# A change to a kernel

A Trainium2 kernel in Tile. Each change is traced through the code before it is run; then its result is given, and at the end why.

## The inputs

From the reference program:

~~~python
D_MODEL = 1024
BATCH = 1
SEQ = 2048
DEPTH = 1
LRU_W = 256
LRU_BLOCKS = 4
LRU_BLOCK_W = LRU_W // LRU_BLOCKS
LRU_C = 8.0
CONV_W = 4
MLSTM_HEADS = 4
MLSTM_HEAD_DIM = 64
MLSTM_W = MLSTM_HEADS * MLSTM_HEAD_DIM
MLSTM_CHUNK = 64
SB_HEADS = 4
SB_HEAD_DIM = 64
SB_W = SB_HEADS * SB_HEAD_DIM
SB_BLOCK = 128
FF = ((8 * D_MODEL // 3 + 255) // 256) * 256
EPS = 1e-6
SPLIT_SIZES = (LRU_W, LRU_W, 2 * MLSTM_W, MLSTM_W, MLSTM_W, MLSTM_HEADS, MLSTM_HEADS,
               SB_W, SB_W, SB_W, D_MODEL, D_MODEL, D_MODEL)
IN_COLS = sum(SPLIT_SIZES)
kernel_name = "hybrid_rglru_mlstm_stickbreaking_block"
_drawn_inputs = setup_inputs
def setup_inputs(seed: int = 0) -> dict:
    key = jax.random.key(seed)
    ks = jax.random.split(key, 24)
    f32 = jnp.float32
    D = D_MODEL
    def nrm(k, shape, fan_in):
        return jax.random.normal(k, shape, f32) * (fan_in ** -0.5)
    a0 = jax.random.uniform(ks[8], (DEPTH, LRU_W), f32, 0.9, 0.999)
    s0 = a0 ** (1.0 / LRU_C)
    lru_lambda = jnp.log(s0) - jnp.log1p(-s0)
    fg_b = (jnp.linspace(3.0, 6.0, MLSTM_HEADS, dtype=f32)[None, :]
            + 0.1 * jax.random.normal(ks[11], (DEPTH, MLSTM_HEADS), f32))
    return {
        "x": jax.random.normal(ks[0], (BATCH, SEQ, D), f32),
        "norm_mix_g": 1.0 + 0.02 * jax.random.normal(ks[1], (DEPTH, D), f32),
        "w_in": nrm(ks[2], (DEPTH, D, IN_COLS), D),
        "conv_lru_w": nrm(ks[3], (DEPTH, CONV_W, LRU_W), CONV_W),
        "lru_wa": nrm(ks[4], (DEPTH, LRU_BLOCKS, LRU_BLOCK_W, LRU_BLOCK_W), LRU_BLOCK_W),
        "lru_ba": 0.02 * jax.random.normal(ks[5], (DEPTH, LRU_W), f32),
        "lru_wx": nrm(ks[6], (DEPTH, LRU_BLOCKS, LRU_BLOCK_W, LRU_BLOCK_W), LRU_BLOCK_W),
        "lru_bx": 0.02 * jax.random.normal(ks[7], (DEPTH, LRU_W), f32),
        "lru_lambda": lru_lambda,
        "conv_mlstm_w": nrm(ks[9], (DEPTH, CONV_W, 2 * MLSTM_W), CONV_W),
        "mlstm_ig_b": 0.1 * jax.random.normal(ks[10], (DEPTH, MLSTM_HEADS), f32),
        "mlstm_fg_b": fg_b,
        "w_out_lru": nrm(ks[12], (DEPTH, LRU_W, D), LRU_W),
        "w_out_mlstm": nrm(ks[13], (DEPTH, MLSTM_W, D), MLSTM_W),
        "w_out_sb": nrm(ks[14], (DEPTH, SB_W, D), SB_W),
        "w_o": nrm(ks[15], (DEPTH, D, D), D),
        "norm_ffn_g": 1.0 + 0.02 * jax.random.normal(ks[16], (DEPTH, D), f32),
        "w_ffn_in": nrm(ks[17], (DEPTH, D, 2 * FF), D),
        "w_ffn_out": nrm(ks[18], (DEPTH, FF, D), FF),
        "final_norm_g": 1.0 + 0.02 * jax.random.normal(ks[19], (D,), f32),
    }
def setup_inputs(seed=0):
    import zlib
    import numpy as np
    out = dict(_drawn_inputs(seed))
    spreads = {}
    factors = {'norm_mix_g': 4.175,
     'lru_ba': 8.0,
     'lru_bx': 8.0,
     'mlstm_ig_b': 134.801,
     'norm_ffn_g': 4.13,
     'final_norm_g': 22.714}
    for name, (base, spread) in spreads.items():
        noise = np.random.default_rng([zlib.crc32(name.encode()), seed]).standard_normal(out[name].shape)
        drawn = base * np.exp(spread * noise) if base else spread * noise
        out[name] = __import__('jax').numpy.asarray(drawn.astype(out[name].dtype))
    for name, factor in factors.items():
        out[name] = (out[name] * factor).astype(out[name].dtype)
    return out
~~~

## The kernel

This version passes the check below. Parts that the changes do not touch are left out, as marked.

~~~python
from contextlib import ExitStack, nullcontext
from functools import partial
import concourse.bass as bass
import concourse.tile as tile
from concourse import mybir
from concourse.masks import make_identity
F32 = mybir.dt.float32
FR = mybir.dt.float32r
F16 = mybir.dt.float16
BF = mybir.dt.bfloat16
I32 = mybir.dt.int32
AF = mybir.ActivationFunctionType
ALU = mybir.AluOpType
PSUM = bass.MemoryType.PSUM
DRAM = bass.MemoryType.DRAM
P = 128
T = 2048
CH = 512
NCH = T // CH
NB = CH // P
KT = 8
FF = 2816
NFT = FF // P
NPAIR = NFT // 2
# ... lines 25 to 27 left out
T3, B11, B21, B22, T1, T2, T4 = range(7)
WCOL = 1056
class Trunk:
    def __init__(self, ctx, tc, ins, out):
        self.ctx, self.tc, self.nc = ctx, tc, tc.nc
        self.I = ins
# ... lines 34 to 38 left out
    def setup(self):
        nc = self.nc
        cp = self.cp = self.pool("const", 1)
        self.ps = self.pool("ps", 1, space=PSUM)
        dr = self.pool("dram", 1, space=DRAM)
# ... lines 44 to 49 left out
        self.nhalf = cp.tile([P, NB], F32, name="nhalf")
        nc.vector.memset(self.nhalf, -0.5)
        self.dR = dr.tile([NCH, P, CH], F32, name="dR")
        self.dQ = dr.tile([2, 2, P, T], F32, name="dQ")
        self.dK = dr.tile([2, 2, P, T], F32, name="dK")
# ... lines 55 to 61 stand in the diff
        self.dA = dr.tile([2, NPAIR, P, 7, 2, CH], F16, name="dA")
        self.dX2 = dr.tile([KT, 2, P, CH], F32, name="dX2")
        self.rs1 = [cp.tile([P, NB], F32, name=f"rs1{c}") for c in range(NCH)]
        self.rs2 = [cp.tile([P, NB], F32, name=f"rs2{c}") for c in range(NCH)]
        nc.scalar.activation(self.rs1[0], self.nhalf, AF.Square)
    def first_constants(self):
        self.g1 = self.cp.tile([P, KT], F32, name="g_mix")
        self.nc.sync.dma_start(self.g1, self.I["g_mix"])
    def constants(self):
        nc, cp = self.nc, self.mp
        def const(name, shape, cp=cp):
            t = cp.tile(shape, F32, name=name)
            nc.sync.dma_start(t, self.I[name])
# ... lines 75 to 83 left out
        nc.sync.dma_start(self.bif, self.I["bif"].to_broadcast([P, 8]))
        self.bd = {}
        for nm in ("wa", "wx"):
            for j in range(2):
                t = self.mp.tile([P, P], F32, name=f"bd{nm}{j}")
                nc.vector.memset(t, 0.0)
                for u in range(2):
                    nc.sync.dma_start(
                        t[64 * u : 64 * u + 64, 64 * u : 64 * u + 64], self.I[nm][2 * j + u]
# ... lines 93 to 117 left out
        V.scalar_tensor_tensor(p, p, 1.0, y, op0=ALU.add, op1=ALU.mult)
        V.tensor_scalar(out, p, 2.0, None, op0=ALU.mult)
    AM = 0.5
    NH = 10
# ... lines 122 to 128 stand in the diff
    RP = "ss"
    MT = "zs"
    WL = 0.0
    WG = 0.0
    phase = "S"
    WH = 0.0
    HL = 0.5
    NA = 0.0
# ... lines 137 to 144 stand in the diff
    def first(self, on):
        return self.tc.high_priority(self.HO) if on else nullcontext()
    def turn(self, key, share):
        n = self.turns.get(key, 0)
        self.turns[key] = n + 1
        return int((n + 1) * share) > int(n * share)
    def hi(self, dst, src, eng):
        nc = self.nc
        if eng == "A":
            nc.scalar.activation(dst, src, AF.Copy)
        elif eng == "V":
# ... lines 156 to 158 left out
    def split(self, hi, lo, src, eng, pool=False):
        self.hi(hi, src, eng)
        (self.nc.gpsimd if pool else self.nc.vector).tensor_tensor(lo, src, hi.bitcast(F32), op=ALU.subtract)
    def weights(self, src, ncol):
# ... lines 163 to 166 left out
        with self.first(self.HP & 1):
            self.nc.sync.dma_start(raw[:, :ncol], src)
            self.split(wh[:, :ncol], wl[:, :ncol], raw[:, :ncol], "P" if self.turn("wh", self.WH if self.phase == "S" else self.WG) else "A",
                       self.turn("wl", self.WL if self.phase == "S" else 0.0))
        return wh, wl
    def dense(self, ps, w, terms, start=True, stop=True):
# ... lines 173 to 179 left out
    def sum_squares(self, pool, xs):
        nc = self.nc
        acc = pool.tile([P, CH], F32, tag="nacc", name="nacc", bufs=1)
        for k in range(KT):
            x = xs(k)
            if k == 0:
                nc.scalar.activation(acc, x, AF.Square)
            else:
                sq = pool.tile([P, CH], F32, tag="h32", name="nsq", bufs=2)
                nc.scalar.activation(sq, x, AF.Square)
                (nc.gpsimd if self.turn("na", self.NA) else nc.vector).tensor_tensor(acc, acc, sq, op=ALU.add)
        return acc
    def rstd(self, pool, acc, tag, bufs, ps="m", copy=True, sqrt=False, ps0=None, rs=None):
        rs = self.rstd_columns(pool, acc, ps0 or ps, sqrt, rs)
        return self.spread(self.diagonals(pool, rs, tag, bufs), pool, tag, bufs, ps, copy)
    def rstd_columns(self, pool, acc, ps0, sqrt=False, rs=None):
        nc, V = self.nc, self.nc.vector
        pss = self.psum(ps0, "pss")
        for b in range(NB):
            nc.tensor.matmul(
                pss[:, b : b + 1], acc[:, b * P : (b + 1) * P], self.ones[:, 0:1], start=True, stop=True
# ... lines 201 to 203 left out
        if sqrt:
            nc.scalar.activation(rs, pss[:, :NB], AF.Sqrt, scale=1.0 / 1024.0, bias=self.eps)
            V.reciprocal(rs, rs)
        else:
            V.tensor_scalar(rs, pss[:, :NB], 1.0 / 1024.0, 1e-6, op0=ALU.mult, op1=ALU.add)
            nc.gpsimd.tensor_tensor(rs, rs, self.nhalf, op=ALU.pow)
        return rs
    def diagonals(self, pool, rs, tag, bufs):
        V = self.nc.vector
        dg = pool.tile([P, NB, P], F32, tag=tag, name="ndg", bufs=bufs)
        for b in range(NB):
            V.tensor_scalar(dg[:, b, :], self.idn, rs[:, b : b + 1], None, op0=ALU.mult)
        return dg
    def spread(self, dg, pool, tag, bufs, ps, copy=False):
        nc = self.nc
        psr = self.psum(ps, "psr")
        for b in range(NB):
            nc.tensor.matmul(psr[:, b * P : (b + 1) * P], self.ones, dg[:, b, :], start=True, stop=True)
        if not copy:
            return psr
        R = pool.tile([P, CH], F32, tag=tag, name="R", bufs=bufs)
        nc.scalar.activation(R, psr, AF.Copy)
        return R
    def make_h(self, pool, src, g, R, dst, ks=range(KT)):
        nc, V = self.nc, self.nc.vector
        hs = []
        for k in ks:
            with self.first(self.HP & 2):
                h32 = pool.tile([P, CH], F32, tag="h32", name="h32", bufs=2)
                V.scalar_tensor_tensor(h32, src(k), g[:, k : k + 1], R, op0=ALU.mult, op1=ALU.mult)
                hh, hl = dst(k)
                self.split(hh, hl, h32, "A", self.turn("hl", self.HL))
            hs.append((hh, hl))
# ... lines 237 to 239 left out
    def x_tile(self, c, k, tag="x", bufs=2):
        x = self.hp.tile([P, CH], F32, tag=tag, name="x", bufs=bufs)
        self.nc.sync.dma_start(x, self.I["xT"][c, k])
        return x
    def h_unscaled(self):
# ... lines 245 to 247 left out
        for k in range(KT):
            if k % 4 == 2:
                self.w0.append(self.weights(self.I["wMV"][k // 4], 1056))
            n = self.NBE
            x = self.ap.tile([P, CH], F32, tag="be" if k < n else "ya", name="x", bufs=n if k < n else 1)
            nc.sync.dma_start(x, self.I["xT"][0, k])
# ... lines 254 to 256 left out
            V.scalar_tensor_tensor(hl, x, g, hh.bitcast(F32), op0=ALU.mult, op1=ALU.subtract)
            xs.append(x)
            hs.append((hh, hl))
        return hs, xs
    def stat(self, c, xs=None):
        p = self.hp
        acc = self.sum_squares(p, lambda k: xs[k] if xs else self.x_tile(c, k))
        R = self.rstd(p, acc, "R", 2, ps="m" if xs else "d", rs=self.rs1[c])
        self.nc.sync.dma_start(self.dR[c], R)
        return R
    def h_of_chunk(self, c):
        p = self.hp
        R = p.tile([P, CH], F32, tag="R", name="R", bufs=2)
        self.nc.sync.dma_start(R, self.dR[c])
        return self.make_h(p, lambda k: self.x_tile(c, k), self.g1, R, lambda k: [p.tile([P, CH], FR, tag="h" + e, name="h" + e, bufs=self.NH) for e in "hl"])
    def S(self, c, hs, at=None):
        nc, V, A = self.nc, self.nc.vector, self.nc.scalar
        I, mp = self.I, self.mp
        st = {}
        R = rs = None
        self.pt = 0
        def psum():
            tag = "d"
            if at and self.pt < self.PT:
                tag = "dzs"[self.pt % 3]
                self.pt += 1
            return self.psum(tag, "psd")
        def scaled(ps):
            if not at:
                return ps
            t = mp.tile([P, CH], F32, tag="cv", name="scl", bufs=1)
            V.tensor_tensor(t, ps, R, op=ALU.mult)
            return t
        def proj(i):
            w = self.weights(I["wS"][i], 1024)
            ps = psum()
            self.dense(ps, w, [(self.wslice(w, k), hs[k]) for k in range(KT)])
            return ps
        def tproj(name, n, per, after=None):
            pss = []
            ws = self.w0 if after else [self.weights(I[name][u], 4 * n) for u in range(2)]
            for b in range(NB):
                ps = psum()
# ... lines 300 to 309 left out
                else:
                    pss.append(ps)
            if after is not None:
                after()
                for b in range(NB):
                    per(b, pss[b])
# ... lines 316 to 319 left out
        def mv(b, ps):
            r = rs[:, b : b + 1] if at else 1.0
            A.activation(vaug[:, b, :, 0:64], ps[:, :256].rearrange("p (h d) -> p h d", h=4), AF.Copy, scale=r)
            V.scalar_tensor_tensor(ifb[:, b, :], ps[:, 256:264], r, self.bif, op0=ALU.mult, op1=ALU.add)
        def first_stat():
            nonlocal R, rs
            R, rs = at()
        tproj("wMV", 264, mv, first_stat if at else None)
        st["vaug"], st["ifb"] = vaug, ifb
        def halo(tag, j, ps):
# ... lines 330 to 334 left out
            if at:
                V.tensor_tensor(x[:, 3:], ps, R, op=ALU.mult)
# ... lines 337 to 429 left out
    def mlstm(self, c, st):
# ... lines 431 to 456 left out
        br = row("sg")
# ... lines 458 to 474 left out
        V.tensor_tensor(Mr, mt[:, 1:], br, op=ALU.subtract)
        dec = row("dec")
        mpv = mt[:, 0:CH].rearrange("p (b t) -> p b t", b=NB)[:, :, 0:1].to_broadcast([4, NB, P])
        V.tensor_tensor(
            dec.rearrange("p (b t) -> p b t", b=NB), mpv, Mr.rearrange("p (b t) -> p b t", b=NB), op=ALU.subtract
        )
        dr = self.dRow[c]
        nc.sync.dma_start(dr[0], Mr)
        nc.sync.dma_start(dr[1], dec)
# ... lines 484 to 491 left out
        nc.sync.dma_start(ex[:, 0 : 4 * CH], dr[0:1].rearrange("o h t -> o (h t)").to_broadcast([P, 4 * CH]))
        for h in range(4):
            us = slice(64 * (h % 2), 64 * (h % 2) + 64)
            ds = slice((4 + h // 2) * CH, (5 + h // 2) * CH)
            nc.sync.dma_start(ex[us, ds], dr[1, h : h + 1, :].to_broadcast([64, CH]))
        V.tensor_scalar(ex[:, 6 * CH :], psg[:, 16:32], -1.0, None, op0=ALU.mult)
        D = ex[:, 0 : 4 * CH].rearrange("p (g t) -> p g t", t=P)
        V.tensor_tensor(
            D, gc.rearrange("p h b -> p (h b)").unsqueeze(2).to_broadcast([P, 16, P]), D, op=ALU.subtract
        )
        nc.gpsimd.affine_select(
            out=D, in_=D, pattern=[[0, 16], [1, P]], compare_op=ALU.is_ge, fill=-1e30, base=0, channel_multiplier=-1
# ... lines 504 to 506 left out
        for p in range(2):
# ... lines 508 to 529 left out
            for b in range(NB):
# ... lines 531 to 535 left out
                states.append(s)
# ... lines 537 to 539 left out
            for u in range(2):
                h = 2 * p + u
                us = slice(64 * u, 64 * u + 64)
                pss = pst("pss")
                for b in range(NB):
                    bs = slice(b * P, (b + 1) * P)
                    PE.matmul(pss[:, bs], k[us, bs], q[us, bs], start=True, stop=True)
                PT = PTs[u]
                V.tensor_tensor(PT, PT, pss.rearrange("p (b t) -> p b t", b=NB), op=ALU.mult)
# ... lines 549 to 564 left out
    def attn(self, c, pairs=(0, 1)):
# ... lines 566 to 568 left out
        for p in pairs:
            y = ap.tile([P, CH], F32, tag="ya", name="ya", bufs=1)
            for u in range(2):
# ... lines 572 to 579 left out
                pav = self.psum("av", "pav")
                for kc in range(c, -1, -1):
# ... lines 582 to 591 left out
                    for i in range(NB):
                        w = (i + 1) * P if top else CH
                        qs = slice(i * P, (i + 1) * P)
                        pz = self.psum("z", "pz")
# ... lines 596 to 602 left out
                        if top:
                            for tl, fill in ((ka, 1.0), (be, 0.0)):
                                nc.gpsimd.affine_select(
                                    out=tl[:, w - P : w], in_=tl[:, w - P : w], pattern=[[-1, P]],
                                    compare_op=ALU.is_ge, fill=fill, base=-1, channel_multiplier=1,
# ... lines 608 to 616 left out
                        at = be
                        eng = nc.gpsimd if self.turn("am", self.AM) else V
                        eng.tensor_tensor(at[:, :w], be[:, :w], cb[:, 1 : w + 1], op=ALU.mult)
                        As.append(at)
                    yield
                    for j in range(NB):
                        i0 = j if top else 0
                        js = slice(j * P, (j + 1) * P)
                        pt = self.psum("s", "pt")
# ... lines 626 to 634 left out
                    yield
# ... lines 636 to 640 left out
        nc, cp = self.nc, self.cp
# ... lines 642 to 654 left out
        nc, V, cp = self.nc, self.nc.vector, self.cp
        ga = cp.tile([P, 1], BF, name="ga" + name, bufs=1)
        self.squares(g, ga, cp.tile([P, KT], mybir.dt.uint8, name="gj" + name))
# ... lines 658 to 664 left out
        return gs, offh
    def squares(self, src, acc, junk):
        with self.nc.allow_low_precision(reason="only the exponent of the sum is used"):
            self.nc.scalar.activation(junk, src, AF.Square, accum_out=acc)
# ... lines 669 to 675 stand in the diff
        V.tensor_scalar(t, ps[:, 0:1].bitcast(I32), 24, None, op0=ALU.logical_shift_right)
        return t
    def power(self, t, off, a=""):
        V, cp = self.nc.vector, self.cp
        n = off.shape[-1]
        e = cp.tile([P, 5], I32, tag=a + "scx", name=a + "scx", bufs=2)[:, :n]
        V.scalar_tensor_tensor(e, self.sgn[:, 5 - max(n, 2) :][:, :n], t, off, op0=ALU.mult, op1=ALU.add)
# ... lines 683 to 692 stand in the diff
    def wforms(self, src, n, off):
        nc, wk, G = self.nc, self.wk, self.nc.gpsimd
        raw = wk.tile([P, 4, n], F32, tag="raw", name="raw", bufs=2)
        nc.sync.dma_start(raw, src)
        yield
        acc = self.cp.tile([P, 1], BF, tag="wacc", name="wacc", bufs=2)
# ... lines 699 to 701 left out
        self.squares(raw.rearrange("p i n -> p (i n)"), acc, junk[:, : 4 * n])
        sm = wk.tile([P, 3, n], F32, tag="sm", name="sm", bufs=1)
        a21, a11, a12, a22 = [raw[:, i] for i in range(4)]
        G.tensor_tensor(sm[:, 0], a21, a22, op=ALU.add)
        G.tensor_tensor(sm[:, 1], sm[:, 0], a11, op=ALU.subtract)
        G.tensor_tensor(sm[:, 2], a12, sm[:, 1], op=ALU.subtract)
        G.tensor_tensor(a21, a11, a21, op=ALU.subtract)
        yield
        yield
        if self.phase == "G" and n == CH:
            yield
            yield
        f = self.power(self.exponent(acc), off() if callable(off) else off)
        m = f.shape[-1] - 1
        yield
        if m == 1:
            for at, x in ((1, raw[:, 1:3]), (S1, sm[:, 0:2]), (0, raw[:, 0:1]), (A22, raw[:, 3:4]), (S4, sm[:, 2:3])):
                k = x.shape[1]
                self.split2(wh[:, at : at + k], wl[:, at : at + k], x, f[:, 0:1])
                yield
        else:
            for i in range(m):
                c = slice(i * P, (i + 1) * P)
                for at, x in ((0, raw), (4, sm)):
                    k = x.shape[1]
                    self.split2(wh[:, at : at + k, c], wl[:, at : at + k, c], x[:, :, c], f[:, i : i + 1])
                    yield
        return (wh, wl), f[:, m : m + 1]
    def wparts(self, src, off):
        gx = self.gx
        raw = gx.tile([P, CH], F32, tag="mraw", name="mraw", bufs=2)
        self.nc.sync.dma_start(raw, src)
        yield
        acc = self.cp.tile([P, 1], BF, tag="macc", name="macc", bufs=1)
        w = gx.tile([P, 2, CH], F16, tag="wm", name="wm", bufs=2)
        self.squares(raw, acc, w[:, 1].bitcast(mybir.dt.uint8)[:, :CH])
        yield
        yield
        yield
        f = self.power(self.exponent(acc, "m"), off(), "m")
        self.split2(w[:, 0], w[:, 1], raw, f[:, 0:1])
        return w, f[:, 1:2]
    def load_item(self, k):
        if k < len(self.items):
            self.work[k] = Work(self.items[k]())
            self.work[k].step()
    def next_weights(self):
        k = self.at
        w = self.work.pop(k).finish()
        self.at = k + 1
        self.load_item(k + 2)
        if k + 1 in self.work:
            self.work[k + 1].step()
        return w
    def fill(self, gen, rate=None):
        w = Work(gen)
        self.fills.append([w, rate, 0.0])
        return w
    hold = False
    def advance(self):
        if self.at in self.work and not self.hold:
            self.work[self.at].step()
        self.fills = [f for f in self.fills if not f[0].done]
        first = True
        for f in self.fills:
            if f[1] is None:
                if first:
                    f[0].step()
# ... lines 770 to 772 left out
            while f[2] >= 1.0:
                f[2] -= 1.0
                f[0].step()
# ... lines 776 to 778 left out
    def product(self, ps, w, i, x, j, n, start):
        mm = self.nc.tensor.matmul
        wh, wl = w
        for k in range(n):
            ks = slice(k * P, (k + 1) * P)
            f = x[k]
            mm(ps, wh[:, i, ks], f[:, j, 0], start=start and k == 0, stop=False, skip_group_check=True)
# ... lines 786 to 793 stand in the diff
        if order is None:
            order = [(0, 0), (0, 1), (1, 0), (1, 1), (2, 0), (2, 1), (3, 0), (4, 0), (4, 1), (5, 0), (6, 0), (3, 1), (6, 1), (5, 1)]
            if len(sides) == 1:
                order = [(i, 0) for i in range(7)]
        for o in order:
            if callable(o):
                o()
                self.advance()
                continue
            step, u = o
            w, x, then = sides[u]
# ... lines 805 to 811 stand in the diff
            self.advance()
    PLACE = {(0, 0): 1, (1, 0): 0, (0, 1): 2, (1, 1): 3}
    def seven(self, q, t, put):
        G = self.nc.gpsimd
        b12, b11, b21, b22 = [q[:, i] for i in range(4)]
        G.tensor_tensor(t, b12, b11, op=ALU.subtract)
        put(B11, b11)
        yield
        put(T1, t)
        G.tensor_tensor(t, b22, t, op=ALU.subtract)
        yield
        put(B21, b21)
        yield
        put(T2, t)
        G.tensor_tensor(t, b21, t, op=ALU.subtract)
        yield
        put(B22, b22)
        yield
        put(T4, t)
        G.tensor_tensor(b12, b22, b12, op=ALU.subtract)
        yield
        put(T3, b12)
        yield
    def inputs(self, src, gs, rs, out, slot, quad, tt, pool, tag):
        V = self.nc.vector
        def load():
            q = quad()
            for (u, j), at in self.PLACE.items():
                self.nc.sync.dma_start(q[:, at], src(u, k + 4 * j))
            return q
        k = 0
        q = load()
# ... lines 844 to 850 stand in the diff
                x = q[:, at]
                V.scalar_tensor_tensor(x, x, gs[:, k + 4 * j : k + 4 * j + 1], R[u], op0=ALU.mult, op1=ALU.mult)
            q0, kk = q, k
            k = kk + 1
            if k < KT // 2:
                q = load()
# ... lines 857 to 863 stand in the diff
        j = pool.tile([P, 2, CH], F16, tag="fs", name="fj", bufs=nf)
        self.squares(aq.rearrange("p i n -> p (i n)"), acc, j.rearrange("p e n -> p (e n)").bitcast(mybir.dt.uint8))
        yield
        yield
        t = self.exponent(acc, "a")
        V.tensor_copy(t_out, t)
        s = self.power(t, self.off, "a")[:, 0:1]
        yield
        def put(i, x):
            f = pool.tile([P, 2, CH], F16, tag="fs", name="fs", bufs=nf)
            self.split2(f[:, 0], f[:, 1], x, s)
            nc.sync.dma_start(dram[:, i], f)
        yield from self.seven(aq, pool.tile([P, CH], F32, tag="tt", name="tt", bufs=nt), put)
    def scales(self, tp, p0, n, name):
        V, cp = self.nc.vector, self.cp
        tf = cp.tile([P, NPAIR], F32, tag="tf", name="tf", bufs=1)[:, :n]
        V.tensor_copy(tf, tp[:, p0 : p0 + n])
        tm = cp.tile([P, 1], F32, tag="tm", name="tm", bufs=2)
        V.tensor_reduce(tm, tf, axis=mybir.AxisListType.X, op=ALU.max)
        V.tensor_scalar(tf, tf, tm, -70.0, op0=ALU.subtract, op1=ALU.max)
# ... lines 884 to 887 left out
    def y_part(self, cp, br):
        nc, V, gx = self.nc, self.nc.vector, self.gx
        acc = self.cp.tile([P, 4], BF, tag="yacc", name="yacc", bufs=1)
        parts = [(u, k) for u in (1, 0) for k in range(2)]
        def load(u, k):
            c = 2 * cp + u
            y = gx.tile([P, CH], F32, tag="mraw", name="yr", bufs=2)
            nc.sync.dma_start(y, self.dY[2 * br + k, :, c * CH : (c + 1) * CH])
            return y
        for n, (u, k) in enumerate(parts):
            y = load(u, k)
            yield
            j = gx.tile([P, 2, CH], F16, tag="fs", name="yj", bufs=3)
            self.squares(y, acc[:, n : n + 1], j[:, 0].bitcast(mybir.dt.uint8)[:, :CH])
        yield
        yield
        yield
        t = self.exponent(acc, "a")
# ... lines 906 to 909 left out
        o = self.cp.tile([P, 2], F32, tag=f"oy{br}", name=f"oy{br}", bufs=1)
        nc.gpsimd.memset(o[:, 0:1], 202.0)
        V.tensor_scalar(o[:, 1:2], tf, -23.0, None, op0=ALU.add)
        self.offy[br] = o
        yield
        for u, k in parts:
            x = load(u, k)
            yield
# ... lines 918 to 924 stand in the diff
        prev = None
        forms = {}
        self.offy = {}
        def y_load(br, u):
            y = gx.tile([P, 2, 2, CH], F16, tag="yt", name="yt", bufs=3)
            nc.sync.dma_start(y, self.dYs[cp, br, u])
# ... lines 931 to 937 stand in the diff
                y = ys[u]
                mm = nc.tensor.matmul
                mm(ps, wm[:, 0, c], y[:, k, 0], start=k == 0, stop=False)
                mm(ps, wm[:, 0, c], y[:, k, 1], start=False, stop=False)
                mm(ps, wm[:, 1, c], y[:, k, 0], start=False, stop=k == 1)
            a, s = aq[:, self.PLACE[u, j]], sg[u, j]
            V.scalar_tensor_tensor(a if br == 0 else s, ps, inv, s, op0=ALU.mult, op1=ALU.mult)
            if br:
                G.tensor_tensor(a, a, s, op=ALU.add)
        for b in range(13):
            last = prev
            if b in hooks:
                hooks[b](forms)
# ... lines 951 to 957 stand in the diff
                wm = self.fill(self.wparts(self.I["wY"][i][:, br], lambda br=br: self.offy[br]))
                ys = {} if b == 0 else {1: y_load(br, 1)}
                sg, c = {}, {}
                def then(step, ps, inv=inv, sg=sg, c=c):
                    if step < 3:
                        c[step] = gx.tile([P, CH], F32, tag="cm", name="cm", bufs=6)
                        A.activation(c[step], ps, AF.Copy)
                        return
                    if step < 6:
                        t = c[step - 3]
                        V.tensor_tensor(t, ps, t, op=ALU.add)
                        A.activation(t, t, AF.Sigmoid, scale=inv)
                    else:
                        t = gx.tile([P, CH], F32, tag="cm", name="cg", bufs=6)
# ... lines 972 to 981 stand in the diff
                    ys[1] = y_load(br, 1)
                ys[0] = y_load(br, 0)
                wm.finish()
            else:
                for n in range(4):
                    mix(n, *last)
                    self.advance()
            if last:
# ... lines 990 to 996 stand in the diff
        f = pool.tile([P, 7, 2, CH], F16, tag=tag, name="mf", bufs=bufs)
        self.nc.sync.dma_start(f, self.dM[cp, p])
        return f
    def project(self, cp, fs):
        nc, V, A, G, gz = self.nc, self.nc.vector, self.nc.scalar, self.nc.gpsimd, self.gz
        facc, xs = {}, {}
        def x_load(q):
            xs[q] = gz.tile([P, 4, CH], F32, tag="xq", name="xq", bufs=2)
            for (u, j), at in self.PLACE.items():
                nc.sync.dma_start(xs[q][:, at], self.I["xT"][2 * cp + u, 2 * q + j])
        def then(step, ps, q, inv, last):
            u, j = [(0, 0), (1, 1), (1, 0), (0, 0), (1, 1), (1, 0), (0, 1)][step]
            x = xs[q][:, self.PLACE[u, j]]
            V.scalar_tensor_tensor(x, ps, inv, x, op0=ALU.mult, op1=ALU.add)
            if last and step >= 3:
                new = u not in facc
                sq = gz.tile([P, CH], F32, tag=f"facc{u}" if new else "u", name="sq", bufs=1 if new else 2)
                A.activation(sq, x, AF.Square)
                if new:
                    facc[u] = sq
                else:
                    G.tensor_tensor(facc[u], facc[u], sq, op=ALU.add)
# ... lines 1019 to 1021 left out
        for q, p0, n in OSTEPS:
# ... lines 1023 to 1025 left out
            self.blocks([(w, fs[p0 : p0 + n], partial(then, q=q, inv=inv, last=p0 + n == KT // 2))], n)
# ... lines 1027 to 1030 left out
    def F1(self, xf, xf1):
        nc, V, A, wk, fc = self.nc, self.nc.vector, self.nc.scalar, self.wk, self.fc
        quads = {}
        def side(cp, up, w, inv):
            c = {}
            if not up:
                quads[cp] = wk.tile([P, 4, CH], F32, tag="qd", name="aq", bufs=2)
            aq = quads[cp]
            def finish(u, j, src):
                a = aq[:, self.PLACE[u, j]]
# ... lines 1041 to 1043 left out
            def then(step, ps):
                if step < 3:
                    c[step] = fc.tile([P, CH], F32, tag="c", name="cm", bufs=5)
                    A.activation(c[step], ps, AF.Copy)
                elif step < 6:
                    t = c[step - 3]
                    V.tensor_tensor(t, ps, t, op=ALU.add)
                    finish(*self.DONE[step], t)
                else:
                    finish(*self.DONE[step], ps)
            return w, xf[cp], then
        def forms(i, cp):
            return self.fill(self.forms(quads[cp], self.tp[cp][:, i : i + 1], self.dA[cp, i], fc, 1, 3))
        for cp in range(2):
            for b in range(4):
                self.blocks([side(cp, b % 2, *self.next_weights())], 4)
                if b % 2:
# ... lines 1061 to 1067 stand in the diff
            self.blocks([side(cp, up, *w) for cp in range(2)], 4)
            for cp in range(2 * up):
                forms(i, cp)
        ws = [self.next_weights(), self.next_weights()]
        self.hold = True
        for cp in range(2):
# ... lines 1074 to 1076 left out
            last = forms(NPAIR - 1, cp)
        return last
    def F2(self, cp, opens=None):
        nc, V, A, wk = self.nc, self.nc.vector, self.nc.scalar, self.wk
        fc = None if opens else self.fc
        cks = [2 * cp, 2 * cp + 1]
        xs = []
        def x_load():
            q = len(xs)
            x = (wk if q < 2 else fc).tile([P, 4, CH], F32, tag="qd", name="xf", bufs=2)
            for (u, j), at in self.PLACE.items():
                nc.sync.dma_start(x[:, at], self.dX1[cks[u], 2 * q + j])
            xs.append(x)
        facc = {}
        def norm(u, j, q):
            x = xs[q][:, self.PLACE[u, j]]
            sq = fc.tile([P, CH], F32, tag="u", name="fsq", bufs=3)
            A.activation(sq, x, AF.Square)
            if u in facc:
                V.tensor_tensor(facc[u], facc[u], sq, op=ALU.add)
            else:
                facc[u] = sq
            if cp == 0:
                nc.sync.dma_start(self.dX2[2 * q + j, u], x)
        def then(step, ps, q, inv, last):
            u, j = [(0, 0), (1, 1), (1, 0), (0, 0), (1, 1), (1, 0), (0, 1)][step]
            x = xs[q][:, self.PLACE[u, j]]
            V.scalar_tensor_tensor(x, ps, inv, x, op0=ALU.mult, op1=ALU.add)
            if last and step >= 3:
                norm(u, j, q)
        for gi, (p0, n) in enumerate(FGROUPS):
            last = gi == len(FGROUPS) - 1
            out = []
            for p in range(p0, p0 + n):
                f = self.slot((gi + cp * len(FGROUPS)) % 2)
                nc.sync.dma_start(f, self.dA[cp, p])
                out.append(f)
            for q in range(4):
# ... lines 1115 to 1117 left out
                if opens and gi == 0 and q == 1:
                    fc = opens()
                if len(xs) == q + 1 < 4 and (fc or q == 0):
                    x_load()
                self.blocks([(w, out, partial(then, q=q, inv=inv, last=last))], n)
            if cp == 1 and gi == 1:
                self.finish_first()
        if cp == 0:
            def finish():
                for u in range(2):
                    R = self.rstd(fc, facc[u], "u", 3, copy=False, ps="av", ps0="m")
                    for k in range(KT):
                        x = fc.tile([P, CH], F32, tag="u", name="xo", bufs=3)
                        nc.sync.dma_start(x, self.dX2[k, u])
                        self.write_out(cks[u], k, x, R)
            self.finish_first = finish
        else:
            Rs = [self.rstd(fc, facc[u], "u", 3, copy=False, sqrt=True, ps="dz"[u]) for u in range(2)]
            for u in range(2):
                for k in range(KT):
                    self.write_out(cks[u], k, xs[k // 2][:, self.PLACE[u, k % 2]], Rs[u])
    def write_out(self, c, k, x, R):
        self.nc.vector.scalar_tensor_tensor(x, x, self.g3[:, k : k + 1], R, op0=ALU.mult, op1=ALU.mult)
        self.nc.sync.dma_start(self.out[c, k], x)
    def weight_items(self):
        I, items, lazy = self.I, [], {}
        def off(tp, cp, p0, n, name):
            key = (name, cp, p0, n)
            if key not in lazy:
                lazy[key] = self.scales(tp[cp], p0, n, f"{name}{p0}{n}")
            return lazy[key]
        for cp in range(2):
            for br, i in self.GORDER:
                items.append(partial(self.wforms, I["wG"][3 * i + br], CH, self.offh1))
            for q, p0, n in OSTEPS:
                o = partial(off, self.tpm, cp, p0, n, "oo")
                items.append(partial(self.wforms, I["wO"][q][:, :, p0 * P : (p0 + n) * P], n * P, o))
        for b in [0, 1, 2, 3, 0, 1, 2, 3] + list(range(4, 2 * NPAIR)):
            items.append(partial(self.wforms, I["wF"][b // 2, b % 2], CH, self.offh2))
        for cp in range(2):
            for gi, (p0, n) in enumerate(FGROUPS):
                for q in range(4):
                    o = partial(off, self.tp, cp, p0, n, "of")
                    items.append(partial(self.wforms, I["wP"][4 * gi + q] if n == 4 else I["wPe"][q], n * P, o))
        return items
    def run(self):
        tc, nc, cp = self.tc, self.nc, self.cp
# ... lines 1165 to 1185 left out
        def at():
            R = self.stat(0, xs)
# ... lines 1188 to 1190 left out
            return R, rs
        for c in range(NCH):
            st = self.S(c, hs, at if c == 0 else None)
            for step in self.ORD[c]:
                if step == "m":
                    self.mlstm(c, st)
                elif step == "L":
                    st["lru"]()
                elif step == "l":
                    self.lru(c, st)
                elif step == "S":
                    st["sb"]()
                elif step == "a":
                    for _ in self.attn(c - 1):
                        pass
                elif step == "t" and c < NCH - 1:
# ... lines 1207 to 1212 left out
        def H(k, out, p, quad):
            return self.inputs(
                lambda u, i: self.I["xT"][2 * k + u, i], self.gs1, self.rs1[2 * k : 2 * k + 2], out, lambda: self.slot(0),
                lambda: quad.tile([P, 4, CH], F32, tag="qd", name="hq", bufs=2),
                lambda: p.tile([P, CH], F32, tag="tt", name="ht", bufs=1), p, "u",
# ... lines 1218 to 1221 left out
        for _ in self.attn(1):
            pass
        sx.close()
        sm.close()
        sa.close()
        self.wk = self.ctx.enter_context(pool("wk", "right"))
        self.phase = "G"
        self.tpm = [cp.tile([P, KT // 2], I32, name=f"tpm{k}", bufs=1) for k in range(2)]
        self.tp = [cp.tile([P, NPAIR], I32, name=f"tp{k}", bufs=1) for k in range(2)]
        self.items, self.work, self.at, self.fills = self.weight_items(), {}, 0, []
        sg, se, sp = [ExitStack() for _ in range(3)]
        self.load_item(0)
        self.load_item(1)
        self.NBE = 6
        xf = [[], []]
        def attn(*parts):
            for c, pairs in parts:
                yield from self.attn(c, pairs)
        for k in range(2):
# ... lines 1241 to 1248 stand in the diff
            def early(forms):
                self.fill(self.y_part(k, 1))
                if k == 0:
# ... lines 1252 to 1273 stand in the diff
            e1 = sp.enter_context(pool(f"e1{k}", "right"))
            self.gz = sp.enter_context(pool(f"gz{k}"))
            for tag, n in (("u", 2), ("facc0", 1), ("facc1", 1), ("tt", 1)):
                self.gz.tile([P, CH], F32, tag=tag, name=tag + "_", bufs=n)
            mer.append(self.merged(k, 3, e1, "e1", 1))
            if k == 0:
                hs = []
                f = self.fill(H(1, hs, self.gz, self.wk), 0.9)
            else:
                f = self.fill(self.inputs(
                    lambda u, i: self.dX1[u, i], self.gs2, self.rs2[0:2], xf[0], lambda: self.slot(0),
# ... lines 1285 to 1290 stand in the diff
            se.close()
        self.fl = self.ctx.enter_context(pool("fl"))
        with ExitStack() as sf, ExitStack() as sd:
            self.fc = sf.enter_context(pool("fc"))
            f = self.fill(self.inputs(
                lambda u, i: self.dX1[2 + u, i], self.gs2, self.rs2[2:4], xf[1], lambda: self.slot(1),
                lambda: self.fc.tile([P, 4, CH], F32, tag="q1", name="hq", bufs=1),
                lambda: self.fc.tile([P, CH], F32, tag="tt", name="ht", bufs=1), self.fc, "fs",
            ), 1.3)
            last = self.F1(xf, f)
            def opens():
                last.finish()
                sf.close()
                self.fc = sd.enter_context(pool("fd"))
                return self.fc
            self.F2(0, opens)
            self.F2(1)
class Work:
    def __init__(self, gen):
        self.gen, self.done, self.value = gen, False, None
    def step(self):
        if not self.done:
            try:
                next(self.gen)
            except StopIteration as e:
                self.done, self.value = True, e.value
    def finish(self):
        while not self.done:
            self.step()
        return self.value
# ... lines 1321 to 1323 left out
def _layout(inp):
# ... lines 1325 to 1341 left out
    a["wY"] = wy.reshape(3, 2, P, 4, 256).transpose(3, 2, 0, 1, 4).reshape(4, P, 3, 512)
# ... lines 1343 to 1347 left out
    wm = np.asarray(inp["w_o"])[0].reshape(KT // 2, 2, P, 4, 2, P)
    def piece(p0, n, wo=wo):
        w = wo[p0 : p0 + n].transpose(3, 2, 4, 1, 0, 5).reshape(4, P, 4, n * P)
        return w[:, :, [2, 0, 1, 3]]
    a["wP"] = np.concatenate([piece(p0, n) for p0, n in FGROUPS if n == 4])
    a["wPe"] = piece(*FGROUPS[-1])
    a["wO"] = piece(0, KT // 2, wm)
# ... lines 1355 to 1368 left out
def kernel(**inputs):
    import numpy as np
    import concourse.bacc as bacc
    from concourse.bass_utils import run_bass_kernel_spmd
# ... lines 1373 to 1384 left out
~~~

## The check

Each version is built for the chip and then run in the instruction-level simulator with its race detector on. The run must end, and the outputs must be finite and agree with the reference within bounds. A version can fail by a data race, a semaphore race, a deadlock, NaN or inf, wrong values, a read of memory that it has not written, or a refusal by the build. The simulator fills memory that was never written with NaN and refuses most reads of bytes that still belong to an earlier tile. Tile gives a tile its slot at its first write; tiles of one tag take their slots in the order in which the code first writes them, while other ready work may be reordered; a deadlock over slots is found when the kernel is built. The race detector takes semaphore waits and drains, with what follows from them, as order. Queue order serves between TensorE's matmuls and transposes, except in the row-tile case below; on another engine it does not order a compute instruction's write after an earlier compute instruction's read, whatever the distance. It also counts as data races, when nothing orders them, two engines on one PSUM bank and 32-partition quadrant, reads included; two matmuls from different row tiles of one tiling mode into one bank and quadrant; and two Pool instructions in which different Q7 cores both read or both write the same 16 partitions, the cores being counted from each operand's start partition. A wait on an engine's compute instruction covers its earlier compute instructions. Most reads of SBUF or PSUM bytes last written under another tensor's name are refused, padding included.

## Change 1, to the kernel above

~~~diff
--- before.py
+++ after.py
@@ -55,7 +55,7 @@
         self.dV = dr.tile([T // P, P, 4, P], F32, name="dV")
         self.dY = dr.tile([6, P, T], F32, name="dY")
         self.dYs = dr.tile([2, 3, 2, P, 2, 2, CH], F16, name="dYs")
-        self.dMq = dr.tile([2, 3, P, 4, CH], F32, name="dMq")
+        self.dMq = dr.tile([2, 4, P, 4, CH], F32, name="dMq")
         self.dM = dr.tile([2, KT // 2, P, 7, 2, CH], F16, name="dM")
         self.dX1 = dr.tile([NCH, KT, P, CH], F32, name="dX1")
         self.dRow = dr.tile([NCH, 2, 4, CH], F32, name="dRow")
@@ -122,7 +122,7 @@
     NBE = 7
     ORD = ["mLltS", "mLlatS", "mLltS", "mLlS"]
     PT = 6
-    NP = dict(d=2, m=1, z=2, s=1, q=1, av=1)
+    NP = dict(d=2, m=1, z=1, s=2, q=1, av=1)
     FT = "dzs"
     PA = 1
     RO = 7
@@ -137,8 +137,8 @@
     HP = 0
     HO = None
     def psum(self, tag, name):
-        if tag == "s" and self.phase != "G":
-            tag = "sq"[self.flip]
+        if tag == "z" and self.map != self.PSG:
+            tag = "zq"[self.flip]
             self.flip ^= 1
         return self.ps.tile([P, CH], F32, tag=tag, name=name, bufs=self.NP[tag])
     flip = 0
@@ -669,7 +669,7 @@
     def exponent(self, acc, a=""):
         nc, V = self.nc, self.nc.vector
         n = acc.shape[-1]
-        ps = self.psum("m", "pse")
+        ps = self.psum(self.map["e"], "pse")
         for i in range(n):
             nc.tensor.matmul(ps[:, 0:1], self.ones16, acc[:, i : i + 1], start=i == 0, stop=i == n - 1)
         t = self.cp.tile([P, 1], I32, tag=a + "sce", name=a + "sce", bufs=2)
@@ -683,10 +683,10 @@
         f = cp.tile([P, 5], I32, tag=a + "scf", name=a + "scf", bufs=3 if a == "a" else 4)[:, :n]
         V.tensor_scalar(f, e, 23, None, op0=ALU.logical_shift_left)
         return f.bitcast(F32)
-    def split2(self, hi, lo, x, s=None):
+    def split2(self, hi, lo, x, s=None, eng=None):
         if s is None:
             self.nc.scalar.activation(hi, x, AF.Copy)
-            self.nc.vector.tensor_tensor(lo, x, hi, op=ALU.subtract)
+            (eng or self.nc.vector).tensor_tensor(lo, x, hi, op=ALU.subtract)
         else:
             self.nc.scalar.activation(hi, x, AF.Copy, scale=s)
             self.nc.vector.scalar_tensor_tensor(lo, x, s, hi, op0=ALU.mult, op1=ALU.subtract)
@@ -786,8 +786,10 @@
             mm(ps, wh[:, i, ks], f[:, j, 1], start=False, stop=False, skip_group_check=True)
             mm(ps, wl[:, i, ks], f[:, j, 0], start=False, stop=k == n - 1, skip_group_check=True)
     STEPS = [("p", A11, B11), ("q", S1, T1), ("p", S2, T2), ("r", A12, B21), ("p", S3, T3), ("q", S4, B22), ("p", A22, T4)]
-    PSF = dict(p="d", q="z", r="s")
-    PSG = dict(p="d", q="q", r="m")
+    PSF = dict(p="d", q="z", r="s", e="m")
+    PSG = dict(p="m", q="q", r="d", e="d")
+    PSI = dict(p="d", q="z", r="m", e="m")
+    map = PSF
     DONE = {3: (0, 0), 4: (1, 1), 5: (1, 0), 6: (0, 1)}
     def blocks(self, sides, n, order=None):
         pss = [{} for _ in sides]
@@ -805,7 +807,7 @@
             acc, i, j = self.STEPS[step]
             new = acc not in pss[u]
             if new:
-                pss[u][acc] = self.psum((self.PSG if self.phase == "G" else self.PSF)[acc], "pf" + acc)
+                pss[u][acc] = self.psum(self.map[acc], "pf" + acc)
             ps = pss[u][acc]
             self.product(ps, w, i, x, j, n, new)
             then(step, ps)
@@ -844,7 +846,7 @@
         dg = [self.diagonals(pool, r, tag, 3 if tag == "fs" else 2) for r in rs]
         yield
         yield
-        R = [self.spread(d, pool, tag, 0, "d" if self.phase == "S" else "z") for d in dg]
+        R = [self.spread(d, pool, tag, 0, "d" if self.phase == "S" else "s") for d in dg]
         yield
         for k in range(KT // 2):
             for (u, j), at in self.PLACE.items():
@@ -857,7 +859,7 @@
             yield
             f = slot()
             out.append(f)
-            yield from self.seven(q0, tt(), lambda i, x: self.split2(f[:, i, 0], f[:, i, 1], x))
+            yield from self.seven(q0, tt(), lambda i, x: self.split2(f[:, i, 0], f[:, i, 1], x, eng=self.nc.gpsimd if i in (B11, B21, B22) else None))
     def forms(self, aq, t_out, dram, pool, nt, nf):
         nc, V = self.nc, self.nc.vector
         acc = self.cp.tile([P, 1], BF, tag="aacc", name="aacc", bufs=2)
@@ -918,7 +920,7 @@
             y = gx.tile([P, 2, CH], F16, tag="fs", name="ys", bufs=3)
             self.split2(y[:, 0], y[:, 1], x, s)
             nc.sync.dma_start(self.dYs[cp, br, u][:, k], y)
-    GORDER = [(br, i) for br in range(3) for i in range(3)] + [(br, 3) for br in range(3)]
+    GORDER = [(0, i) for i in range(4)] + [(br, i) for br in (1, 2) for i in range(3)] + [(1, 3), (2, 3)]
     def gates(self, cp, hs, hooks):
         nc, V, A, G, gx = self.nc, self.nc.vector, self.nc.scalar, self.nc.gpsimd, self.gx
         tpm = self.tpm[cp]
@@ -931,7 +933,7 @@
             return y
         def mix(n, br, i, ys, wm, sg, aq):
             u, j = [(1, 0), (1, 1), (0, 0), (0, 1)][n]
-            ps = self.psum("z" if self.quiet else "m", "py")
+            ps = self.psum("d", "py")
             wm, inv = wm.value
             for k in range(2):
                 c = slice(k * 256 + j * P, k * 256 + j * P + P)
@@ -951,7 +953,7 @@
             if b < 12:
                 br, i = self.GORDER[b]
                 w, inv = self.next_weights()
-                if br == 0 or i < 3:
+                if (br, i) != (2, 3):
                     aq = self.wk.tile([P, 4, CH], F32, tag="qd", name="mq", bufs=2)
                     if br:
                         nc.sync.dma_start(aq, self.dMq[cp, i])
@@ -972,10 +974,10 @@
                         A.activation(t, ps, AF.Sigmoid, scale=inv)
                     sg[self.DONE[step]] = t
                 prev = (br, i, ys, wm, sg, aq)
-                order = [0, 1, 2, 5, 4, 3, 6]
+                order = [1, 0, 3, 2, 5, 4, 6]
                 if last:
                     at = [partial(mix, n, *last) for n in range(4)]
-                    order = [0, at[0], 1, at[1], 2, at[2], 5, at[3], 4, 3, 6]
+                    order = [1, 0, at[0], at[1], 2, 5, at[2], 4, 3, at[3], 6]
                 self.blocks([(w, hs, then)], KT // 2, [(o, 0) if isinstance(o, int) else o for o in order])
                 if b == 0:
                     self.yfirst.finish()
@@ -990,7 +992,7 @@
                 br, i, aq0 = last[0], last[1], last[-1]
                 if br == 2:
                     forms[i] = self.fill(self.forms(aq0, tpm[:, i : i + 1], self.dM[cp, i], gx, 1, 3))
-                elif i < 3:
+                elif (br, i) != (1, 3):
                     nc.sync.dma_start(self.dMq[cp, i], aq0)
         return forms
     def merged(self, cp, p, pool, tag, bufs):
@@ -1061,7 +1063,7 @@
                     forms(b // 2, cp)
             if cp == 0:
                 xf1.finish()
-                self.phase = "F"
+                self.map = self.PSF
         for b in range(4, 2 * NPAIR - 2):
             i, up = divmod(b, 2)
             w = self.next_weights()
@@ -1241,8 +1243,8 @@
             self.gx = sg.enter_context(pool(f"gx{k}"))
             sq = ExitStack()
             self.ap = sq.enter_context(pool(f"ap{k}"))
-            self.quiet = False
-            at = Work(attn((2, (0, 1)), (3, (0,))) if k == 0 else attn((3, (1,))))
+            self.map = self.PSG
+            at = Work(attn((2 + k, (0, 1))))
             at.finish()
             self.yfirst = self.fill(self.y_part(k, 0), 2.0)
             mer = []
@@ -1252,22 +1254,21 @@
                     ylast.append(self.fill(self.y_part(k, 2)))
             def late(forms):
                 at.finish()
-                self.quiet = True
                 ylast.append(self.fill(self.y_part(k, 2)))
             def sb(forms):
                 ylast[0].finish()
             def merged(forms):
                 at.finish()
-                self.quiet = True
                 sq.close()
                 self.ge = se.enter_context(pool(f"ge{k}", "right"))
+                load(0, forms)
             def load(p, forms):
                 forms[p].finish()
                 mer.append(self.merged(k, p, self.ge, "e", 3))
             ylast = []
-            hooks = {1: early, 6: sb, 9: merged, 10: partial(load, 0), 11: partial(load, 1), 12: partial(load, 2)}
+            hooks = {1: early, 7: sb, 10: merged, 11: partial(load, 1), 12: partial(load, 2)}
             if k:
-                hooks[5] = late
+                hooks[6] = late
             forms = self.gates(k, hs, hooks)
             forms[3].finish()
             sg.close()
@@ -1285,6 +1286,7 @@
                     lambda: self.wk.tile([P, 4, CH], F32, tag="qd", name="hq", bufs=2),
                     lambda: self.gz.tile([P, CH], F32, tag="tt", name="ht", bufs=1), self.gz, "u",
                 ), 0.9)
+            self.map = self.PSI
             self.project(k, mer)
             f.finish()
             sp.close()
~~~

### Trace

1. Hunks in order.
- `dMq` grows from 3 to 4 DRAM slots per `cp`.
- `NP` turns z=2, s=1 into z=1, s=2.
- `psum` now alternates "zq" for tag "z" whenever `self.map != self.PSG`. The old "sq" alternation is gone.
- `exponent` takes its bank from `self.map["e"]`.
- `split2` gains `eng`.
- The maps are PSF, PSG and PSI, and `blocks` reads `self.map`.
- `inputs` puts its two R tiles in "s" outside phase S, and sends B11, B21 and B22 low parts to GpSimd.
- `GORDER` is reordered; `mix` uses "d"; aq allocation and the dMq store have new conditions; step orders are new.
- F1 sets the map instead of the phase.
- `run` sets the maps, shifts the attention parts, and moves the hooks.

2. PSUM total. 2+1+1+2+1+1 = 8 tiles of [P, 512] fp32, which is 8 banks. The Trainium skill's PSUM page gives 8 banks of 2 KiB, so it fits exactly, as 2+1+2+1+1+1 did before.

3. Does the z/q alternation starve anyone in phase S? The class default `map = PSF` differs from PSG, so "z" gives z, q, z, q. In `S(0)`, `psum()` draws "dzs"[pt%3]: d, z, s, d for the four `tproj` tiles held until `after()`. That takes two d, one z and one s. `stat(0, xs)` runs on "m" in between, pss first and then psr, and pss is read before psr is written. pt=4 gives q and pt=5 gives s. This fits. The body of `pst` and the other users of MT and RP are left out; capacity per tag is still two for z and two for s. Only a z tile held across two later z tiles would be a new trouble, and no printed line shows one.

4. `attn` in phase G: `pz` has one bank (z) and `pt` has two (s). Both are drawn inside their loops. `at.finish()` follows `Work(...)` at once, so the whole attention is traced before the gates, and no other user of z or s stands between. A single z slot costs overlap only, on what is printed.

5. Attention parts. k=0 traces chunk 2, k=1 traces chunk 3, both pairs each. `y_part(cp, br)` reads chunks 2cp and 2cp+1: 0 and 1 for k=0, done before phase G, and 2 and 3 for k=1. Chunk 3 is traced before `yfirst` of k=1 is filled. Every dY byte has its writer first.

6. Gate banks under PSG: p="m" (1), q="q" (1), r="d", with exponent and `mix` also on "d" (2). p lives from step 0 to step 6, q from step 1 to step 5. Does anything long-lived sit in d? r is written at step 3 and read by `then(3)` immediately; pse is read by the shift; py is read by one `scalar_tensor_tensor`. That last one writes `a` only when br == 0, otherwise `s`, so for br 1 and 2 it does not wait for aq's load. For br 0, the previous aq in that slot leaves by its dMq store, or at the start of k=1 by work already traced. No cycle through d.

7. Step orders. c[0], c[1], c[2] must precede 3, 4, 5. p must accumulate 0, 2, 4, 6 in that order, since c[2] is p after 0 and 2, and q must take 1 then 5. Order `[1, 0, 3, 2, 5, 4, 6]`: c1, c0, 3 uses c0, c2, 5 uses c2 and q=1+5, 4 uses c1 and p=0+2+4, 6. Order `[1, 0, at0, at1, 2, 5, at2, 4, 3, at3, 6]` keeps all these too. `new` is true for q at step 1 and p at step 0, so the start flags are right.

8. Tag "cm", bufs 6, four tiles per block. Block b leaves c1, c0, c2, cg live. The next block writes c1' and c0' (six), then mix 0 reads (1,0), which is c2, and mix 1 reads (1,1), which is c1. c2' is written only after these, and cg' comes after mix 3. In strict rotation c2' needs c1's slot, freed by mix 1, and cg' needs c0's slot, which is (0,0), freed by mix 2. It closes. "yt" with 3: prev ys1, prev ys0 and the new ys1, with the new ys0 after all mixes.

9. New GORDER: b 0-3 is (0,0..3); 4-6 is (1,0..2); 7-9 is (2,0..2); 10 is (1,3); 11 is (2,3). dMq by hand: (0,0) is stored in b=1 and loaded at b=4; (0,3) is stored in b=4 into index 3, legal with 4 slots, and loaded at b=10. (1,0) is stored in b=5 and loaded at b=7; (1,2) is stored in b=7 and loaded at b=9. (1,3) is not stored; b=11 skips allocation and the local `aq` is still that of b=10, so the (2,3) mixes add onto it. Every load has its store traced first.

10. Are y parts ready? `offy[1]` and dYs[.,1] are first needed at b=4. `y_part(k,1)` is filled at b=1 and has b=1..3 with 11 advances each, 33 against roughly 15 steps. The lines after the first fill step are partly left out, but the old order had only b=1 and 2. br 2 starts at b=7, where `sb` finishes ylast[0]; for k=1 `late` appends it at b=6. Closed by `hooks = {1: early, 7: sb, ...}` and `hooks[6] = late`.

11. Forms and hooks. (2,0) is filled in b=8, (2,1) in b=9, (2,2) in b=10 and (2,3) in b=12. load(0) comes at b=10, load(1) at 11, load(2) at 12, so each key exists. For slots in "qd" (2): aq(9) waits for aq(7), whose forms are finished by load(0) at b=10 before any mix on aq(9). aq(10) waits for aq(8), finished at b=11 before its mixes. No traced consumer precedes what would free it. `merged` closes ap before ge opens and then loads into ge, so the pool nesting is unchanged.

12. R tiles in "s". In project k=0 and k=1 the map is PSI: d, z/q, m, with exponent m. None is s, so two held R tiles do not block. r on m is read by `then(3)` before an exponent is traced. `f.finish()` precedes the next attention. In F1 the map stays PSI while `xf1` holds both s banks; `self.map = self.PSF` comes only after `xf1.finish()`. Afterwards two-sided blocks need d twice, z and q, and s twice; side 0 and side 1 take the two names, and an even count repeats the same pairing.

13. Phase now stays "G" through F. `wforms` gets two more yields for n == CH, and `next_weights` calls `finish()`, so nothing is lost. F2's final `ps="dz"[u]` takes d for u=0, and z and q in turn for u=1, after the blocks.

14. GpSimd `split2`: x is SBUF fp32, hi and lo are SBUF fp16, and no PSUM operand is involved. The engine has `tensor_tensor`, computes in fp32, and all operands start at partition 0, so each Q7 core keeps to its own partitions. `seven` puts b11, b21, b22 unchanged, and later G ops only read them or write b12 and t. Tile orders ACT's hi before it.

15. Weighing. No fault was found in printed lines. The riskiest new access is the b=10 load of `dMq[cp, 3]`, closed by the store under `elif (br, i) != (1, 3)` in b=4 and the enlarged tile. What remains is a slot cycle through the alternating z in the left-out mLSTM and attention lines. The forecast is a pass.

Verdict before the run: it passes the check (chance of passing: 79 in 100).

### Result

The version read memory that it had not written, or went out of bounds.

~~~text
RuntimeError: Attempt to read data for sbuf tensor tpm0_6349 (id: 1086) accessed memory that's partially uninitialized
~~~

## Why change 1 failed

Another version passed the same check. Against the failing version (the hunks that bear on the fault; 2 others are left out):

~~~diff
--- before.py
+++ after.py
@@ -860,7 +860,12 @@
             f = slot()
             out.append(f)
             yield from self.seven(q0, tt(), lambda i, x: self.split2(f[:, i, 0], f[:, i, 1], x, eng=self.nc.gpsimd if i in (B11, B21, B22) else None))
-    def forms(self, aq, t_out, dram, pool, nt, nf):
+    def fill_forms(self, key, *args):
+        known = []
+        w = self.fill(self.forms(known, *args))
+        self.formed[key] = w, known
+        return w
+    def forms(self, known, aq, t_out, dram, pool, nt, nf):
         nc, V = self.nc, self.nc.vector
         acc = self.cp.tile([P, 1], BF, tag="aacc", name="aacc", bufs=2)
         j = pool.tile([P, 2, CH], F16, tag="fs", name="fj", bufs=nf)
@@ -869,6 +874,7 @@
         yield
         t = self.exponent(acc, "a")
         V.tensor_copy(t_out, t)
+        known.append(True)
         s = self.power(t, self.off, "a")[:, 0:1]
         yield
         def put(i, x):
@@ -991,7 +997,7 @@
             if last:
                 br, i, aq0 = last[0], last[1], last[-1]
                 if br == 2:
-                    forms[i] = self.fill(self.forms(aq0, tpm[:, i : i + 1], self.dM[cp, i], gx, 1, 3))
+                    forms[i] = self.fill_forms(("oo", cp, i), aq0, tpm[:, i : i + 1], self.dM[cp, i], gx, 1, 3)
                 elif (br, i) != (1, 3):
                     nc.sync.dma_start(self.dMq[cp, i], aq0)
         return forms
@@ -1055,7 +1061,7 @@
                     finish(*self.DONE[step], ps)
             return w, xf[cp], then
         def forms(i, cp):
-            return self.fill(self.forms(quads[cp], self.tp[cp][:, i : i + 1], self.dA[cp, i], fc, 1, 3))
+            return self.fill_forms(("of", cp, i), quads[cp], self.tp[cp][:, i : i + 1], self.dA[cp, i], fc, 1, 3)
         for cp in range(2):
             for b in range(4):
                 self.blocks([side(cp, b % 2, *self.next_weights())], 4)
@@ -1145,6 +1151,10 @@
         I, items, lazy = self.I, [], {}
         def off(tp, cp, p0, n, name):
             key = (name, cp, p0, n)
+            for p in range(p0, p0 + n):
+                work, known = self.formed[name, cp, p]
+                while not known:
+                    work.step()
             if key not in lazy:
                 lazy[key] = self.scales(tp[cp], p0, n, f"{name}{p0}{n}")
             return lazy[key]
@@ -1230,6 +1240,7 @@
         self.phase = "G"
         self.tpm = [cp.tile([P, KT // 2], I32, name=f"tpm{k}", bufs=1) for k in range(2)]
         self.tp = [cp.tile([P, NPAIR], I32, name=f"tp{k}", bufs=1) for k in range(2)]
+        self.formed = {}
         self.items, self.work, self.at, self.fills = self.weight_items(), {}, 0, []
         sg, se, sp = [ExitStack() for _ in range(3)]
         self.load_item(0)
~~~

`scales` reads a column of `tpm0` before its `forms` generator has traced `V.tensor_copy(t_out, t)`. That is an order of tracing, so Tile sees no earlier write to wait for.

The new `GORDER` puts (2,2) at b=9, so its `forms` is filled only at the end of b=10. Before, (2,2) was b=8 and was filled in b=9. The first `wO` item, index 12, takes step 1 in `load_item` at b=10 and step 2 in `next_weights` at b=11. Its third step comes in the first `advance` of b=11. Unless `n == CH` adds two yields, its fourth comes in the second, and that step calls `off()` and `scales`.

`advance` steps the weights before the fills, so `forms[2]` has had one step. It reaches `t_out` only on its third. The `finish()` in `load(2)` comes only at b=12, too late. That the first piece is columns 0 to 2 is likely; `OSTEPS` is not printed.

The repair's `while not known: work.step()` in `off`, fed by `known.append(True)` and `self.formed`, forces the write to be traced first. That cures it. The rule comes from the message and the check's statement on unwritten memory. A chip would be harmed (not run): by the code, stale bits would enter the maximum and the scales.

The trace in hindsight. Step 11 had the dates right, "(2,2) in b=10" and "load(2) at 12", but tested only `load` and the slots. It said "No traced consumer precedes what would free it", and never asked who reads `tpm` itself.

The reader is `V.tensor_copy(tf, tp[:, p0 : p0 + n])` in `scales`, reached through `f = self.power(self.exponent(acc), off() if callable(off) else off)`. Step 13 came to `wforms` and its yields but asked only whether anything was lost, since `next_weights` calls `finish()`. It did not ask whether `off()` could run too early.

Counting generator steps would have shown it: two for item 12 before the first `advance` of b=11, and the fourth calls `off()` unless `n == CH`; three are needed by `forms[2]`. Step 9 checked the DRAM slots of the reordered blocks and left out the `tpm` columns. Step 15 then named the `dMq[cp, 3]` load as the riskiest access, which its own count had closed.

To carry over. When blocks that feed step-driven generators are reordered, count the steps of each producer and each prefetched consumer up to the shared tile. A `finish()` placed later does not protect a lazy read that a weight prefetch reaches first.
